# A change to a kernel

A Trainium2 kernel in Tile. Each change is traced through the code before it is run; then its result is given, and at the end why.

## The inputs

From the reference program:

~~~python
D_MODEL = 1024
BATCH = 1
SEQ = 256
DEPTH = 2
DEC_BATCH = 8
DEC_SEQ = 8
PAST_LEN = 2048
PAGE_SIZE = 128
N_MIXERS = 2
N_LAYERS_A = (DEPTH + 1) // 2
N_LAYERS_B = DEPTH // 2
EPS = 1e-6
D_A = 2 * D_MODEL
G_A = 8
DG_A = D_A // G_A
CHUNK_A = 128
H_B = 8
DK_B = D_MODEL // 8
DV_B = 2 * D_MODEL // H_B
D_B = H_B * DV_B
QK_B = 2 * H_B * DK_B
PROJ_B = QK_B + 2 * D_B + 2 * H_B
CONV_B = 4
CHUNK_B = 64
F_BIAS_INIT = 3.0
D_FF = 2816
CONV_F = 3
kernel_name = "hybrid_gmlp_mlstm_convffn_step"
_drawn_inputs = setup_inputs
def setup_inputs(seed: int = 0) -> dict:
    key = jax.random.key(seed)
    ks = jax.random.split(key, 32)
    def nrm(k, shape, scale):
        return jax.random.normal(k, shape, jnp.float32) * scale
    return {
        "x_prompt": nrm(ks[0], (BATCH, SEQ, D_MODEL), 1.0),
        "x_sample": nrm(ks[1], (DEC_BATCH, DEC_SEQ, D_MODEL), 1.0),
        "state_mlstm_C": nrm(ks[2], (N_LAYERS_B, DEC_BATCH, H_B, DK_B, DV_B), 0.1),
        "state_mlstm_n": nrm(ks[3], (N_LAYERS_B, DEC_BATCH, H_B, DK_B), 0.5),
        "state_mlstm_m": nrm(ks[4], (N_LAYERS_B, DEC_BATCH, H_B), 1.0),
        "state_mlstm_conv": nrm(ks[5], (N_LAYERS_B, DEC_BATCH, CONV_B - 1, QK_B), 1.0),
        "state_ffn_conv": nrm(ks[6], (DEPTH, DEC_BATCH, CONV_F - 1, D_FF), 1.0),
        "norm_mix_g": 1.0 + nrm(ks[7], (DEPTH, D_MODEL), 0.02),
        "norm_ffn_g": 1.0 + nrm(ks[8], (DEPTH, D_MODEL), 0.02),
        "final_norm_g": 1.0 + nrm(ks[9], (D_MODEL,), 0.02),
        "a_w_in": nrm(ks[10], (N_LAYERS_A, D_MODEL, 2 * D_A), D_MODEL ** -0.5),
        "a_ln_g": 1.0 + nrm(ks[11], (N_LAYERS_A, D_A), 0.02),
        "a_ln_b": nrm(ks[12], (N_LAYERS_A, D_A), 0.02),
        "a_w_s": nrm(ks[13], (N_LAYERS_A, G_A, CHUNK_A, CHUNK_A), CHUNK_A ** -0.5),
        "a_b_s": 1.0 + nrm(ks[14], (N_LAYERS_A, G_A, CHUNK_A), 0.1),
        "a_w_out": nrm(ks[15], (N_LAYERS_A, D_A, D_MODEL), D_A ** -0.5),
        "b_w_in": nrm(ks[16], (N_LAYERS_B, D_MODEL, PROJ_B), D_MODEL ** -0.5),
        "b_conv_w": nrm(ks[17], (N_LAYERS_B, CONV_B, QK_B), CONV_B ** -0.5),
        "b_conv_b": nrm(ks[18], (N_LAYERS_B, QK_B), 0.02),
        "b_bias_i": nrm(ks[19], (N_LAYERS_B, H_B), 0.1),
        "b_bias_f": F_BIAS_INIT + nrm(ks[20], (N_LAYERS_B, H_B), 0.5),
        "b_gn_g": 1.0 + nrm(ks[21], (N_LAYERS_B, D_B), 0.02),
        "b_w_out": nrm(ks[22], (N_LAYERS_B, D_B, D_MODEL), D_B ** -0.5),
        "f_w_up": nrm(ks[23], (DEPTH, D_MODEL, 2 * D_FF), D_MODEL ** -0.5),
        "f_conv_w": nrm(ks[24], (DEPTH, CONV_F, D_FF), CONV_F ** -0.5),
        "f_conv_b": nrm(ks[25], (DEPTH, D_FF), 0.02),
        "f_w_down": nrm(ks[26], (DEPTH, D_FF, D_MODEL), D_FF ** -0.5),
    }
def setup_inputs(seed=0):
    import zlib
    import numpy as np
    out = dict(_drawn_inputs(seed))
    spreads = {}
    factors = {'final_norm_g': 2.845, 'a_ln_g': 2.909, 'a_ln_b': 2.906, 'b_gn_g': 6.943, 'f_conv_b': 3.72}
    for name, (base, spread) in spreads.items():
        noise = np.random.default_rng([zlib.crc32(name.encode()), seed]).standard_normal(out[name].shape)
        drawn = base * np.exp(spread * noise) if base else spread * noise
        out[name] = __import__('jax').numpy.asarray(drawn.astype(out[name].dtype))
    for name, factor in factors.items():
        out[name] = (out[name] * factor).astype(out[name].dtype)
    return out
~~~

## The kernel

This version passes the check below. Parts that the changes do not touch are left out, as marked.

~~~python
from contextlib import ExitStack, contextmanager
import numpy as np
import concourse.bass as bass
import concourse.bacc as bacc
import concourse.tile as tile
from concourse import mybir
from concourse.bass_utils import run_bass_kernel_spmd
F32 = mybir.dt.float32
F32R = mybir.dt.float32r
AF = mybir.ActivationFunctionType
ALU = mybir.AluOpType
MULT, ADD, SUB, MAX = ALU.mult, ALU.add, ALU.subtract, ALU.max
P = 128
EPS = 1e-6
TP = 256
NB, NS = 8, 8
T = TP + NB * NS
D = 1024
KD = D // P
DA = 2048
KA = DA // P
NH = 8
DK = 128
DV = 256
DFF = 2816
KF = DFF // P
CW = DV + 2
V_MIX, V_FFN, V_FIN, V_GN, V_LG, V_LB, V_CB, V_FB, V_FW, V_CW = 0, 16, 32, 40, 56, 72, 88, 104, 148, 280
NVEC = V_CW + 64
class Net:
    def __init__(self, nc, tc, I, O):
        self.nc, self.tc, self.I, self.O = nc, tc, I, O
    def pin(self, ins):
        self.tc.keep_in_program_order(ins)
    def mm(self, out, lhsT, rhs, start, stop):
        self.pin(self.nc.tensor.matmul(out, lhsT, rhs, start=start, stop=stop))
    def tr(self, out, in_, ident):
        self.pin(self.nc.tensor.transpose(out, in_, ident))
    def tr_some(self, out, in_, ident):
        self.pin(self.nc.tensor.matmul(out, in_, ident, start=True, stop=True, is_transpose=True))
    def mm3(self, out, ah, al, bh, bl, start, stop):
        self.mm(out, ah, bh, start, False)
        self.mm(out, ah, bl, False, False)
        self.mm(out, al, bh, False, stop)
    def weights(self):
        I = self.I
        q = []
        def add(w, b, *groups, k0=0):
            for kn in groups:
                q.append((w, b, k0, kn))
                k0 += kn
# ... lines 52 to 57 left out
        def ffn(l):
            for b in range(2 * KF):
                add(I["f_up"][l], b, 8)
            for b in range(KD):
                add(I["f_dn"][l], b, 8, 7, 7)
# ... lines 63 to 81 left out
    AHEAD, SPLIT_AHEAD = 4, 1
    EARLY_OUT = {(4, 5): (0, 1), (5, 3): (2,), (5, 5): (3, 4), (6, 3): (5,), (6, 5): (6, 7)}
    def prefetch(self, n, m):
        nc = self.nc
        while len(self.loaded) < min(n, len(self.wq)):
            w, b, k0, kn = self.wq[len(self.loaded)]
            raw = self.wraw.tile([P, 8, P], F32, tag="raw", name="raw")
            nc.sync.dma_start(raw[:, :kn, :], w[b, :, k0:k0 + kn, :])
            self.loaded.append(raw)
        while len(self.halved) < min(m, len(self.wq)):
# ... lines 92 to 94 left out
            wh = self.wsp.tile([P, 8, P], F32R, tag="wh", name="wh")
            wl = self.wsp.tile([P, 8, P], F32R, tag="wl", name="wl")
# ... lines 97 to 106 left out
    def behind_split(self):
        with self.tc.issue_after(self.last_split.ins), self.tc.issue_after(self.last_low.ins):
            yield
    def take(self):
        i = self.used
        self.prefetch(i + 1 + self.AHEAD, i + 1 + self.SPLIT_AHEAD)
        self.used += 1
        wl = self.halved[i]
        self.halved[i] = None
        return wl, self.wq[i][3]
    def chunk(self, ps, rhs, first, last):
        (wh, wl), kn = self.take()
        for k in range(kn):
            xh, xl = rhs(k)
            self.mm(ps[:, :T], wh[:, k, :], xh, first and k == 0, False)
            self.mm(ps[:, :T], wh[:, k, :], xl, False, False)
            self.mm(ps[:, :T], wl[:, k, :], xh, False, last and k == kn - 1)
    def block(self, kt, rhs):
        ps = self.psm.tile([P, 512], F32, tag="pm", name="pm")
        done = 0
        while done < kt:
            kn = self.wq[self.used][3]
            self.chunk(ps, lambda k: rhs(done + k), done == 0, done + kn == kt)
            done += kn
        return ps
    def vec(self, c):
        return self.vecs[:, c:c + 1]
    def norm_block(self, m, gcol):
        nc = self.nc
        x = self.xT[:, m, :]
        g = self.vec(gcol + m)
        nc.scalar.activation(self.xh[:, m, :], x, AF.Copy, scale=g)
        nc.vector.scalar_tensor_tensor(self.xl[:, m, :], x, g, self.xh[:, m, :].bitcast(F32), op0=MULT, op1=SUB)
    def square_block(self, m, keep=False):
        nc = self.nc
        x = self.xT[:, m, :]
        if m == 0:
            self.acc = self.tp.tile([P, T], F32, tag="acc", name="acc", bufs=2)
            nc.scalar.activation(self.acc, x, AF.Square)
        else:
            self.sq = self.tp.tile([P, T], F32, tag="sq", name="sq", bufs=2)
            nc.scalar.activation(self.sq, x, AF.Square)
            if not keep:
                nc.vector.tensor_tensor(self.acc, self.acc, self.sq, op=ADD)
    @staticmethod
    def spread(x):
        return x.rearrange("p (g d s) -> p g d s", g=4, d=2)
    @staticmethod
    def twice(x):
        return x.rearrange("p (g s) -> p g s", g=4).unsqueeze(2).to_broadcast([P, 4, 2, 16])
    def tokens(self, a, t):
        return a[:, (0, P, T - P)[t]:(P, TP, T)[t]]
    def norm_cols(self, parts=None, twice=False):
        nc = self.nc
        parts = parts or [self.acc]
        pc = self.psa.tile([P, 512], F32, tag="pa", name="pc")
        pv = pc[:, 0:6].rearrange("p (t e) -> p t e", e=2)
        if twice:
            acc2 = self.tp.tile([P, P], F32, tag="acc2", name="acc2", bufs=1)
            nc.vector.tensor_copy(self.spread(acc2), self.twice(self.acc[:, TP:]))
        for t in range(3):
            for i, a in enumerate(parts):
                a_t = acc2 if twice and t == 2 else self.tokens(a, t)
                self.mm(pv[:, t, :], a_t, self.ones[:, :2], i == 0, i == len(parts) - 1)
        rc = self.tp.tile([P, 3], F32, tag="rc", name="rc", bufs=2)
        ms = self.tp.tile([P, 3], F32, tag="ms", name="ms", bufs=2)
        nc.vector.tensor_scalar(ms, pv[:, :, 0], 1.0 / D, EPS, op0=MULT, op1=ADD)
        nc.gpsimd.tensor_tensor(rc, ms, self.mhalf.to_broadcast([P, 3]), op=ALU.pow)
        self.rc, self.rc_twice = rc, twice
    def norm_row(self):
        nc = self.nc
        dg = self.tp.tile([P, T], F32, tag="sq", name="dg", bufs=2)
        pb = self.psa.tile([P, 512], F32, tag="pa", name="pb")
        for t in range(2):
            nc.vector.tensor_scalar(dg[:, t * P:(t + 1) * P], self.ident, self.rc[:, t:t + 1], None, op0=MULT)
        if self.rc_twice:
            nc.vector.tensor_scalar(dg[:, TP:].rearrange("p (g s) -> p g s", g=4), self.spread(self.ident)[:, :, 0, :],
                                    self.rc[:, 2:3], None, op0=MULT)
        else:
            nc.vector.tensor_scalar(dg[:, TP:], self.ident[:, 64:], self.rc[:, 2:3], None, op0=MULT)
        self.mm(pb[:, :T], self.ones, dg, True, True)
        rb = self.tp.tile([P, T], F32, tag="rb", name="rb", bufs=1)
        nc.scalar.copy(rb, pb[:, :T])
        self.rb = rb
    def x_rhs(self, k):
        return self.xh[:, k, :], self.xl[:, k, :]
    def residual(self, m, ps):
        x = self.xT[:, m, :]
        self.nc.vector.tensor_tensor(x, ps[:, :T], x, op=ADD)
    def residual_norm(self, m, ps, gcol):
        self.residual(m, ps)
        self.norm_block(m, gcol)
        self.square_block(m)
    def split(self, yh, yl, y):
        self.nc.scalar.copy(yh, y)
        self.nc.vector.tensor_tensor(yl, y, yh.bitcast(F32), op=SUB)
    def layer_a(self):
        nc, tc, I, O = self.nc, self.tc, self.I, self.O
        with tc.tile_pool(name="ya", bufs=1) as yp, tc.tile_pool(name="la", bufs=1) as lp:
            yh = yp.tile([P, KA, T], F32R, name="yh_a")
            yl = yp.tile([P, KA, T], F32R, name="yl_a")
            v = lp.tile([P, 3, DA], F32, name="v_a")
            st = lp.tile([P, 3, 4, 6], F32, name="st_a")
            mv = lp.tile([P, 3, 2], F32, name="mv_a")
            ws = lp.tile([P, NH, P], F32, name="ws_a")
            wss = lp.tile([P, NH, 64], F32, name="wss_a")
            bs = lp.tile([P, NH, P], F32, name="bs_a")
            rsum = lp.tile([P, NH, P], F32, name="rs_a")
            trit = lp.tile([P, P], F32, name="trit")
            bdt = lp.tile([P, 64], F32, name="bdt")
            pvt = {}
            def load_ws():
                nc.sync.dma_start(ws, I["a_ws"])
                nc.sync.dma_start(trit, I["trit"])
                nc.gpsimd.memset(wss[:64], 0.0)
                nc.sync.dma_start(wss[64:], I["a_wss"])
                nc.sync.dma_start(bdt[64:], I["bdt"])
                nc.sync.dma_start(bs, I["a_bs"].to_broadcast([P, NH, P]))
                nc.gpsimd.tensor_tensor(ws, ws, trit.unsqueeze(1).to_broadcast([P, NH, P]), op=MULT)
                nc.gpsimd.tensor_tensor(wss[64:], wss[64:], bdt[64:].unsqueeze(1).to_broadcast([64, NH, 64]), op=MULT)
            def row_sums():
                for i in range(2):
                    pr = self.psa.tile([P, 512], F32, tag="pa", name="pr")
                    self.mm(pr, self.ones, ws[:, 4 * i:4 * i + 4, :], True, True)
                    nc.scalar.copy(rsum[:, 4 * i:4 * i + 4, :].rearrange("p g t -> p (g t)"), pr)
            def v_nat(b, vT):
                q, c = b // 4, b % 4
                if c == 0:
                    pvt[q] = [self.psa.tile([P, 512], F32, tag="pa", name="pvt") for _ in range(3)]
                for t in range(3):
                    self.tr(pvt[q][t][:, c * P:(c + 1) * P], self.tokens(vT, t), self.ident)
                if c == 3:
                    for t in range(3):
                        vv = v[:, t, q * 512:(q + 1) * 512]
                        nc.scalar.activation(vv, pvt[q][t], AF.Gelu_apprx_tanh, scale=self.rc[:, t:t + 1])
                        nc.vector.bn_stats(st[:, t, q, :], vv)
            prev = None
            for b in range(16):
# ... lines 245 to 258 left out
                prev = lp.tile([P, T], F32, tag="vT", name="vT", bufs=2)
                nc.vector.tensor_copy(prev, ps[:, :T])
            ve = lp.tile([P, 3], F32, name="ve_a")
            rs = lp.tile([P, 3], F32, name="rstd_a")
            def v_stats():
                for t in range(3):
                    nc.vector.bn_aggr(mv[:, t, :], st[:, t])
                nc.vector.tensor_scalar(ve, mv[:, :, 1], EPS, None, op0=ADD)
                nc.gpsimd.tensor_tensor(rs, ve, self.mhalf.to_broadcast([P, 3]), op=ALU.pow)
                nc.vector.scalar_tensor_tensor(ve, mv[:, :, 0], -1.0, rs, op0=MULT, op1=MULT)
            def normalise(q):
                for t in range(3):
                    vv = v[:, t, q * 512:(q + 1) * 512]
                    nc.scalar.activation(vv, vv, AF.Identity, scale=rs[:, t:t + 1], bias=ve[:, t:t + 1])
            def v_rows(q):
                cs = slice(q * 512, (q + 1) * 512)
                gB = lp.tile([P, 512], F32, tag="gB", name="gB", bufs=2)[64:]
                bB = lp.tile([P, 512], F32, tag="bB", name="bB", bufs=2)[64:]
                nc.sync.dma_start(gB, I["a_ln_g"][:, cs].to_broadcast([64, 512]))
                nc.sync.dma_start(bB, I["a_ln_b"][:, cs].to_broadcast([64, 512]))
                nc.vector.tensor_tensor(gB, gB, v[64:, 2, cs], op=MULT)
                nc.vector.tensor_tensor(bB, bB, gB, op=ADD)
                nc.sync.dma_start(O["chunk_v"][:, cs], bB)
            us = {}
            def mix(b):
                g = b // 2
                pm = self.psa.tile([P, 512], F32, tag="pa", name="pmix")
# ... lines 286 to 288 left out
                b2 = lp.tile([P, 1, P], F32, tag="b2", name="b2", bufs=2)
                nc.vector.scalar_tensor_tensor(b2, rsum[:, g:g + 1, :], self.vec(V_LB + b), bs[:, g:g + 1, :], op0=MULT, op1=ADD)
                y = self.tp.tile([P, T], F32, tag="yf", name="y_a", bufs=2)
# ... lines 292 to 301 left out
            for b in range(16):
# ... lines 303 to 306 left out
                t = lp.tile([P, T], F32, tag="ur", name="ur", bufs=2)
                nc.vector.tensor_tensor(t, ps[:, :T], self.rb, op=MULT)
                u = lp.tile([P, T], F32, tag="u", name="u", bufs=6)
# ... lines 310 to 324 left out
    def ffn(self, l, gnext):
        nc, tc, I, O = self.nc, self.tc, self.I, self.O
        NPAD = 2 + TP + 10 * NB
        NC = NPAD - 2
        with tc.tile_pool(name=f"yf{l}", bufs=1) as yp, tc.tile_pool(name=f"lf{l}", bufs=1) as lp:
            yh = yp.tile([P, KF, T], F32R, name=f"yh_f{l}")
            yl = yp.tile([P, KF, T], F32R, name=f"yl_f{l}")
            stt = lp.tile([P, KF, 16], F32, name=f"fst{l}")
            nst = lp.tile([P, KF, 18], F32, name=f"fns{l}")
            nc.sync.dma_start(stt, I["f_state"][l])
            pads = []
            for i in range(3):
                pd = lp.tile([P, NPAD], F32, name=f"fpad{l}_{i}")
# ... lines 338 to 340 left out
            def conv(b, ps):
# ... lines 342 to 349 left out
                cv = lp.tile([P, NC], F32, tag="cv", name="fcv", bufs=3)
# ... lines 351 to 354 left out
                gl = lp.tile([P, T], F32, tag="gl", name="fgl", bufs=4)
# ... lines 356 to 359 left out
            def gate(b, ps):
                gl = gls.pop(b)
                y = self.tp.tile([P, T], F32, tag="yf", name="y_f", bufs=2)
                nc.vector.tensor_tensor(y, ps[:, :T], self.rb, op=MULT)
                nc.vector.tensor_tensor(y, y, gl, op=MULT)
                self.split(yh[:, b, :], yl[:, b, :], y)
# ... lines 366 to 386 left out
    def final(self, block, lp):
        nc, O = self.nc, self.O
        pts = {}
        def to_rows(m, xg):
            q, c = m // 4, m % 4
            if c == 0:
                pts[q] = [self.psa.tile([P, 512], F32, tag="pa", name="pyt") for _ in range(2)] + \
                    [self.psm.tile([P, 512], F32, tag="pm", name="pyt2")] if q else \
                    [self.psa.tile([P, 512], F32, tag="pa", name="pyt") for _ in range(3)]
            for t in range(3):
                self.tr(pts[q][t][:, c * P:(c + 1) * P], self.tokens(xg, t), self.ident)
        prev = None
        for m in range(KD):
# ... lines 400 to 404 left out
            prev = lp.tile([P, T], F32, tag="cv", name="xg", bufs=3)
            nc.scalar.activation(prev, self.xT[:, m, :], AF.Copy, scale=self.vec(V_FIN + m))
        pc = self.psm.tile([P, 512], F32, tag="pm", name="pc")
        pv = pc[:, 0:6].rearrange("p (t e) -> p t e", e=2)
        rc = self.tp.tile([P, 3], F32, tag="rc", name="rcf", bufs=2)
        ms = self.tp.tile([P, 3], F32, tag="ms", name="msf", bufs=2)
# ... lines 411 to 417 left out
        for t in range(3):
            ps, n = (slice(0, P), P) if t < 2 else (slice(64, P), 64)
            y = lp.tile([P, D], F32, tag="yo", name="yo", bufs=3)
# ... lines 421 to 423 left out
    def layer_b(self):
        nc, tc, I, O = self.nc, self.tc, self.I, self.O
        mm, mm3 = self.mm, self.mm3
        NPAD = 3 + TP + 11 * NB
        NC = NPAD - 3
        KSC = DK ** -0.5
        with ExitStack() as ctx:
            lp = ctx.enter_context(tc.tile_pool(name="lb", bufs=1))
            stt = lp.tile([P, 16, 24], F32, name="bst")
            nst = lp.tile([P, 16, 27], F32, name="bns")
            n0 = lp.tile([P, NH, NB], F32, name="n0")
            nS = lp.tile([P, NH, NB], F32, name="nS")
            nP = lp.tile([P, NH], F32, name="nP")
            gnh = lp.tile([P, 16], F32, name="gnh")
            colsT = lp.tile([P, 3, 96], F32, name="cols")
            X = lp.tile([P, 392], F32R, name="X")
            sel = lp.tile([P, NH, P], F32R, name="sel")
            mk = lp.tile([P, NB + 5], F32, name="mk")
            mxb = lp.tile([P, 64], F32, name="mxb")
            gm = lp.tile([P, 4, NH], F32, name="gm")
            mo = lp.tile([8, 9], F32, name="mo")
            mkr = lp.tile([P, NB], F32R, name="mkr")
            pads = []
            for i in range(3):
                pd = lp.tile([P, NPAD], F32, name=f"bpad{i}")
                nc.gpsimd.memset(pd[:, 0:3], 0.0)
                pads.append(pd)
            def seg(x):
                return x.rearrange("p (b s) -> p b s", s=NS)
            spread, twice = self.spread, self.twice
            def gates(rp):
                bif = rp.tile([40, 1 + NB], F32, name="bif")
                rst = rp.tile([40, 2, T], F32, name="rst")
                selr = rp.tile([40, NH, P], F32, name="selr")
                RS = rp.tile([P, T], F32, name="RS")
                RS2 = rp.tile([P, P], F32, name="RS2")
# ... lines 460 to 470 left out
                def row(name, n=T):
                    return rp.tile([8, n], F32, name=name)
                b, m, aM, g = [row("g" + str(i)) for i in range(4)]
                zi, az = [rp.tile([40, T], F32, name=n) for n in ("zi", "az")]
# ... lines 475 to 478 left out
                pg = self.psm.tile([P, 512], F32, tag="pm", name="pg")
# ... lines 480 to 483 left out
                gr = rp.tile([64, T], F32, name="gr")
                nc.scalar.copy(gr, pg[64:, :T])
                nc.vector.tensor_tensor(gr, pg[:64, :T], gr, op=ADD)
                self.norm_cols(twice=True)
                p0 = self.block(KD, self.x_rhs)
                self.norm_row()
                nc.vector.tensor_tensor(zi, gr[:40], self.rb[:40, :], op=MULT)
                qk_epi(0, 0, p0)
                nc.vector.tensor_scalar(zi, zi, bif[:, 0:1], None, op0=ADD)
                nc.vector.scalar_tensor_tensor(az, z, -1.0, z, op0=MULT, op1=MAX)
                nc.scalar.activation(az, az, AF.Exp, scale=-1.0)
                nc.scalar.activation(az, az, AF.Ln, bias=1.0)
                qk_epi(0, 1, self.block(KD, self.x_rhs))
# ... lines 497 to 507 left out
                ML = M[:, TP + NS - 1::NS]
# ... lines 509 to 526 left out
                pt = self.psa.tile([P, 512], F32, tag="pa", name="pt")
# ... lines 528 to 534 left out
            S = [dict() for _ in range(NH)]
            Y = {}
            def qk_epi(h, j, ps):
                s = S[h]
                blk = j * NH + h
                pd = pads[(2 * h + j) % 3]
                ps_ = pd[:, 259:].rearrange("p (b e) -> p b e", e=11)
                nc.gpsimd.tensor_copy(ps_[:, :, 0:3], stt[:, blk, :].rearrange("p (b e) -> p b e", e=3))
                nc.vector.tensor_tensor(pd[:, 3:259], ps[:, :TP], self.rb[:, :TP], op=MULT)
                nc.vector.tensor_tensor(ps_[:, :, 3:11], seg(ps[:, TP:T]), seg(self.rb[:, TP:]), op=MULT)
                nc.gpsimd.tensor_copy(nst[:, blk, 0:24].rearrange("p (b e) -> p b e", e=3), ps_[:, :, 8:11])
                nc.gpsimd.tensor_copy(nst[:, blk, 24:27], pd[:, 256:259])
                cv = lp.tile([P, NC], F32, tag="cv", name="bcv", bufs=2)
                w = V_CW + blk
                nc.scalar.activation(cv, pd[:, 0:NC], AF.Identity, scale=self.vec(w), bias=self.vec(V_CB + blk))
                for i in (1, 2, 3):
                    nc.vector.scalar_tensor_tensor(cv, pd[:, i:i + NC], self.vec(w + 16 * i), cv, op0=MULT, op1=ADD)
                th = lp.tile([P, NC], F32, tag="th", name="bth", bufs=2)
                nc.scalar.activation(th, cv, AF.Tanh, scale=0.5)
                qs = lp.tile([P, T], F32, tag="qs", name="qs", bufs=2)
                nc.vector.scalar_tensor_tensor(qs[:, :TP], th[:, :TP], 1.0, cv[:, :TP], op0=ADD, op1=MULT)
                tv, c_ = [x[:, 256:].rearrange("p (b e) -> p b e", e=11)[:, :, 3:11] for x in (th, cv)]
                nc.vector.scalar_tensor_tensor(seg(qs[:, TP:T]), tv, 1.0, c_, op0=ADD, op1=MULT)
                nm = "kh" if j else "qh"
                n = P if j else TP
                hh = lp.tile([P, n], F32R, tag=nm, name=nm, bufs=1)
                ll = lp.tile([P, n], F32R, tag=nm + "l", name=nm + "l", bufs=1)
                if j:
                    s["ks"] = lp.tile([P, P], F32, tag="ks", name="ks", bufs=1)
                    nc.scalar.copy(spread(s["ks"]), twice(qs[:, TP:T]))
                self.split(hh, ll, qs[:, :n])
                s["qk"[j]] = (qs, hh, ll)
            def v_epi(h, j, ps):
                vT = lp.tile([P, 384], F32, tag="vT", name="vTb", bufs=2)
                nc.scalar.copy(vT[:, :TP], ps[:, :TP])
                nc.scalar.copy(spread(vT[:, TP:]), twice(ps[:, TP:T]))
                S[h].setdefault("vT", []).append(vT)
            def scores(h):
                s = S[h]
                q, qh, ql = s["q"]
                k, kh, kl = s["k"]
                pb = self.psa.tile([P, 512], F32, tag="pa", name="pMb")
                mm(pb[:, :392], sel[:, h, :], X, True, True)
                sc = self.psa.tile([P, 512], F32, tag="pa", name="psc")
                mm3(sc[:, :TP], kh, kl, qh, ql, True, True)
                mm(sc[:, TP:384], k[:, P:TP], q[:, P:TP], True, True)
                mm(sc[:, 384:448], s["ks"], q[:, TP:T], True, True)
                dec = hp.tile([P, NB], F32, tag="dec", name="dec", bufs=2)
                nc.vector.tensor_copy(dec, pb[:, 384:392])
                Qd = Qz.rearrange("p (g i r) -> p g i r", g=4, i=2)[:, :, :, :NS]
                nc.vector.scalar_tensor_tensor(Qd, q[:, TP:T].rearrange("p (g i t) -> p g i t", g=4, i=2), 0.5,
                                               pb[:, T:384].rearrange("p (g i t) -> p g i t", g=4, i=2), op0=MULT, op1=MULT)
                w = hp.tile([P, 448], F32, tag="w", name="w", bufs=1)
                nc.vector.scalar_tensor_tensor(w[:, 384:], pb[:, TP:T], colsT[:, 2, h:h + 1], mxb, op0=SUB, op1=MAX)
                for (o, c0, t) in ((0, 0, 0), (TP, P, 1)):
                    nc.scalar.activation(w[:, o:o + TP - c0], pb[:, c0:TP], AF.Exp, scale=-1.0, bias=colsT[:, t, h:h + 1])
                nc.scalar.activation(w[:, 384:], w[:, 384:], AF.Exp, scale=-1.0)
                for o in (0, TP):
                    nc.gpsimd.affine_select(w[:, o:o + P], w[:, o:o + P], pattern=[[1, P]], compare_op=ALU.is_ge, fill=0.0,
                                            base=0, channel_multiplier=-1)
                Pf = hp.tile([P, 448], F32, tag="Pf", name="Pf", bufs=1)
                Ph = hp.tile([P, 384], F32R, tag="Ph", name="Ph", bufs=1)
                Pl = hp.tile([P, 384], F32R, tag="Pl", name="Pl", bufs=1)
                Pr = hp.tile([P, 64], F32R, tag="Pr", name="Pr", bufs=1)
                nc.vector.scalar_tensor_tensor(Pf, sc[:, :448], 0.25 * KSC, w, op0=MULT, op1=MULT)
                self.split(Ph, Pl, Pf[:, :384])
                nc.vector.tensor_scalar(Pr, Pf[:, 384:], mk[:, NB:NB + 1], None, op0=MULT)
                nc.vector.tensor_tensor(spread(Ps)[:, :, 0, :], Pf[:, 384:].rearrange("p (g s) -> p g s", g=4),
                                        Pr.bitcast(F32).rearrange("p (g s) -> p g s", g=4), op=SUB)
                s["P"] = (Ph, Pl, dec)
            def v_nat(h):
                s = S[h]
                pv = [self.psa.tile([P, 512], F32, tag="pa", name="pv") for _ in range(2)]
                dsts = [pv[t // 2][:, (t % 2) * DV:] for t in range(3)]
                for t in range(3):
                    for e in range(2):
                        self.tr(dsts[t][:, e * P:(e + 1) * P], s["vT"][e][:, t * P:(t + 1) * P], self.ident)
                for t in (2, 0, 1):
                    dst = dsts[t]
                    sc = self.rc[:, t:t + 1]
                    nc.scalar.activation(vh[:, t, :DV], dst[:, :DV], AF.Copy, scale=sc)
                    nc.vector.scalar_tensor_tensor(vl[:, t, :DV], dst[:, :DV], sc, vh[:, t, :DV].bitcast(F32), op0=MULT, op1=SUB)
            def k_nat(h):
                s = S[h]
                ks = s["k"][0]
                pk = self.psa.tile([P, 512], F32, tag="pa", name="pk")
                for t in range(3):
                    self.tr(pk[:, t * P:(t + 1) * P], ks[:, t * P:(t + 1) * P] if t < 2 else s["ks"], self.ident)
                kgh = hp.tile([P, 2, P], F32R, tag="kgh", name="kgh", bufs=1)
                kgl = hp.tile([P, 2, P], F32R, tag="kgl", name="kgl", bufs=1)
                kr = hp.tile([P, 2, P], F32R, tag="kr", name="kr", bufs=1)
                kz = hp.tile([P, 2, P], F32R, tag="kz", name="kz", bufs=1)
                src = pk[:, 2 * P:3 * P]
                for i in range(2):
                    nc.vector.tensor_scalar(kr[:, i, :], src, gm[:, 2 + i, h:h + 1], None, op0=MULT)
                    nc.vector.scalar_tensor_tensor(kz[:, i, :], src, gm[:, i, h:h + 1], kr[:, i, :].bitcast(F32), op0=MULT, op1=SUB)
                for t in range(2):
                    g = colsT[:, t, 32 + h:33 + h]
                    src = pk[:, t * P:(t + 1) * P]
                    nc.scalar.activation(kgh[:, t, :], src, AF.Copy, scale=g)
                    nc.vector.scalar_tensor_tensor(kgl[:, t, :], src, g, kgh[:, t, :].bitcast(F32), op0=MULT, op1=SUB)
                s["kg"] = (kgh, kgl, kz)
            def state_in(h):
                S[h]["C"] = []
                for i in range(4):
                    C0 = hp.tile([P, 2, CW], F32, tag="C0", name="C0", bufs=8)
                    nc.sync.dma_start(C0, I["C0"][h, :, 2 * i:2 * i + 2, :])
                    S[h]["C"].append(C0)
            def inter(h):
                s = S[h]
                s["num2"] = self.psa.tile([P, 512], F32, tag="pa", name="num")
                for i in range(2):
                    for g in range(4):
                        mm(s["num2"][32 * g:32 * g + 32, :CW], Qz[:, 80 * g + 32 * i:80 * g + 32 * i + 32], s["C"][g][:, i, :],
                           i == 0, False)
            def state_sample(h):
                s = S[h]
                kz = s["kg"][2]
                s["pcs"] = [self.psa.tile([P, 512], F32, tag="pa", name="pcs") for _ in range(4)]
                for i in range(2):
                    for v in (vh, vl):
                        for g in range(4):
                            r = slice(32 * g, 32 * g + 32)
                            mm(s["pcs"][g][:, i * DV:(i + 1) * DV], kz[r, i, :], v[r, 2, :DV], v is vh, v is vl)
            def state_out(h, g):
                s = S[h]
                dec, C0, pcs = s["P"][2], s["C"][g], s["pcs"][g]
                for u in range(2):
                    b = 2 * g + u
                    nc.vector.scalar_tensor_tensor(C0[:, u, :DV], C0[:, u, :DV], dec[:, b:b + 1], pcs[:, u * DV:(u + 1) * DV],
                                                   op0=MULT, op1=ADD)
                nc.sync.dma_start(O["Cs"][h, :, 2 * g:2 * g + 2, :], C0[:, :, :DV])
            def numer(h):
                s = S[h]
                Ph, Pl, dec = s["P"]
                num = [self.psa.tile([P, 512], F32, tag="pa", name="num") for _ in range(2)] + [s["num2"]]
                d = num[2][:, :CW]
                mm(d, Ps, vh[:, 2, :], False, False)
                mm(d, Ps, vl[:, 2, :], False, True)
                d = num[0][:, :CW]
                mm3(d, Ph[:, 0:P], Pl[:, 0:P], vh[:, 0, :], vl[:, 0, :], True, True)
                d = num[1][:, :CW]
                mm3(d, Ph[:, P:TP], Pl[:, P:TP], vh[:, 0, :], vl[:, 0, :], True, False)
                mm3(d, Ph[:, TP:384], Pl[:, TP:384], vh[:, 1, :], vl[:, 1, :], False, True)
                s["num"] = num
            def stats(h):
                s = S[h]
                num, mv, dn = s.pop("num"), mvs[h % 2], dns[h % 2]
                bst = hp.tile([P, 3, 6], F32, tag="bstat", name="bstat", bufs=1)
# ... lines 684 to 687 left out
                rd = hp.tile([P, 3], F32, tag="rd", name="rd", bufs=1)
                nc.vector.tensor_tensor(rd, dn, colsT[:, :, 64 + h], op=MAX)
                nc.vector.reciprocal(rd, rd)
                t1 = hp.tile([P, 3], F32, tag="t1", name="t1", bufs=1)
                nc.vector.tensor_tensor(t1, mv[:, :, 1], rd, op=MULT)
                nc.vector.tensor_tensor(t1, t1, rd, op=MULT)
                nc.vector.tensor_scalar(t1, t1, EPS, None, op0=ADD)
                sl = hp.tile([P, 3], F32, tag="sl", name="sl", bufs=1)
                nc.gpsimd.tensor_tensor(sl, t1, self.mhalf.to_broadcast([P, 3]), op=ALU.pow)
                nc.vector.tensor_tensor(sl, sl, rd, op=MULT)
                nb = hp.tile([P, 3], F32, tag="nb", name="nb", bufs=1)
                nc.vector.scalar_tensor_tensor(nb, mv[:, :, 0], -1.0, sl, op0=MULT, op1=MULT)
                for t in range(3):
                    nc.scalar.activation(hn[:, t, :], num[t][:, :DV], AF.Identity, scale=sl[:, t:t + 1], bias=nb[:, t:t + 1])
            def state_prompt(h):
                s = S[h]
                kgh, kgl, kz = s["kg"]
                dec = s["P"][2]
                pc = self.psa.tile([P, 512], F32, tag="pa", name="pCp")
                for t in range(2):
                    mm3(pc[:, :CW], kgh[:, t, :], kgl[:, t, :], vh[:, t, :], vl[:, t, :], t == 0, t == 1)
                for i in range(2):
                    mm(pc[:, 264:272], kz[:, i, :], mkr, i == 0, i == 1)
                Cp = hp.tile([P, DV], F32, tag="Cp", name="Cp", bufs=1)
                nc.scalar.copy(Cp, pc[:, :DV])
                nc.sync.dma_start(O["Cp"][h], Cp)
                nc.scalar.copy(nP[:, h:h + 1], pc[:, DV:DV + 1])
                nc.vector.tensor_tensor(nS[:, h, :], n0[:, h, :], dec, op=MULT)
                nc.vector.tensor_tensor(nS[:, h, :], nS[:, h, :], pc[:, 264:272], op=ADD)
            def o_epi(h, j, ps):
                o = lp.tile([P, T], F32, tag="ob", name="o_b", bufs=1)
                nc.vector.tensor_tensor(o, ps[:, :T], self.rb, op=MULT)
                th = lp.tile([P, T], F32, tag="tho", name="th_o", bufs=4)
                nc.scalar.activation(th, o, AF.Tanh, scale=0.5)
                S[h].setdefault("o", []).append(th)
            def finish(h):
                s = S[h]
                yh = hp.tile([P, 2, T], F32R, tag="yhb", name="yhb", bufs=6)
                yl = hp.tile([P, 2, T], F32R, tag="ylb", name="ylb", bufs=6)
                for e in range(2):
                    pt = self.psa.tile([P, 512], F32, tag="pa", name="phn")
# ... lines 729 to 732 left out
                    y = self.tp.tile([P, T], F32, tag="yf", name="y_b", bufs=2)
# ... lines 734 to 738 left out
            def early(h, r):
                for m in self.EARLY_OUT.get((h, r), ()):
                    self.residual(m, self.block(8, lambda k: Y[k]))
            with tc.tile_pool(name="rows", bufs=1) as rp:
                second = gates(rp)
            hp = ctx.enter_context(tc.tile_pool(name="hb", bufs=1))
            vh = hp.tile([P, 3, CW], F32R, name="vh")
            vl = hp.tile([P, 3, CW], F32R, name="vl")
            Qz = hp.tile([P, 4 * 80], F32, name="Qz")
            Ps = hp.tile([P, P], F32R, name="Ps")
            hn = hp.tile([P, 3, DV], F32, name="hn")
# ... lines 750 to 755 left out
            for i in range(2):
                dns.append(hp.tile([P, 3], F32, name=f"dn{i}"))
                mvs.append(hp.tile([P, 3, 2], F32, name=f"mv{i}"))
            def blk():
                return self.block(KD, self.x_rhs)
            part, done = {}, {}
            def begin(m):
                part[m] = self.psm.tile([P, 512], F32, tag="pm", name="pm")
                n = self.wq[self.used][3]
                self.chunk(part[m], lambda k: Y[8 + k], True, False)
                done[m] = 8 + n
            def hand_over(h):
                inter(h)
                state_sample(h)
                for g in (0, 1):
                    state_out(h, g)
            def close(h):
                for g in (2, 3):
                    state_out(h, g)
                numer(h)
                state_prompt(h)
            state_in(0)
# ... lines 778 to 838 left out
            nc.sync.dma_start(O["nP"], nP)
            nc.sync.dma_start(O["nS"], nS)
            for m in range(KD):
                ps = part.get(m)
# ... lines 843 to 847 left out
    def run(self):
        nc, tc, I, O = self.nc, self.tc, self.I, self.O
        with tc.tile_pool(name="const", bufs=1) as cp, tc.tile_pool(name="xp", bufs=1) as xp, \
                tc.tile_pool(name="wraw", bufs=4) as wraw, tc.tile_pool(name="wsp", bufs=3) as wsp, \
                tc.tile_pool(name="tp", bufs=2) as tp, \
                tc.tile_pool(name="psm", bufs=3, space=bass.MemoryType.PSUM) as psm, \
                tc.tile_pool(name="psa", bufs=5, space=bass.MemoryType.PSUM) as psa:
            self.wraw, self.wsp, self.tp, self.psm, self.psa = wraw, wsp, tp, psm, psa
            self.xT = xp.tile([P, KD, T], F32, name="xT")
            self.xh = xp.tile([P, KD, T], F32R, name="xh")
            self.xl = xp.tile([P, KD, T], F32R, name="xl")
            self.vecs = cp.tile([P, NVEC], F32, name="vecs")
            self.ident = cp.tile([P, P], F32, name="ident")
            self.ones = cp.tile([P, P], F32, name="ones")
            self.mhalf = cp.tile([P, 1], F32, name="mhalf")
            self.weights()
            nc.vector.memset(self.mhalf, -0.5)
            warm = cp.tile([P, 1], F32, name="warm")
            nc.scalar.activation(warm, self.mhalf, AF.Gelu_apprx_tanh)
            nc.vector.memset(self.ones, 1.0)
            pw = psa.tile([P, 512], F32, tag="pa", name="pw")
# ... lines 869 to 883 left out
def _blocks(w, order=None):
    K, N = w.shape
    b = w.reshape(K // P, P, N // P, P).transpose(2, 1, 0, 3)
    return np.ascontiguousarray(b if order is None else b[order])
def _cols(v):
    return v.reshape(-1, P).T
def _lay_out(i):
# ... lines 891 to 900 left out
    a["a_wss"] = np.ascontiguousarray(np.tile(ws[:, :NS, :NS].transpose(2, 0, 1), (NB, 1, NB)))
# ... lines 902 to 925 left out
    C = i["state_mlstm_C"][0]
# ... lines 927 to 949 left out
    tok = s // 32 * 16 + s % 16
    low, odd = s // 16 % 2, s // 8 % 2
    a["blk"] = np.concatenate([tok[:, None] // NS == np.arange(NB)[None, :], np.stack(
        [low, 1 - odd, odd, (1 - odd) * low, odd * low], axis=1)], axis=1).astype(f)
    a["mxb"] = np.where((tok[:, None] // NS == q[None, :] // NS) & (tok[:, None] <= q[None, :]), f(-1e30), f(1e4))
    return a
_OUTS = dict(y=(T, D), chunk_v=(64, DA), f_state=(2, P, KF, 18), b_state=(P, 16, 27), Cp=(NH, P, DV),
             Cs=(NH, P, NB, DV), nP=(P, NH), nS=(P, NH, NB), m=(8, 9))
def kernel(**inputs):
    arrays = _lay_out({k: np.asarray(v) for k, v in inputs.items()})
    nc = bacc.Bacc("TRN2", target_bir_lowering=False, num_devices=1)
    I = {k: nc.dram_tensor("in_" + k, v.shape, F32, kind="ExternalInput").ap() for k, v in arrays.items()}
    O = {k: nc.dram_tensor("out_" + k, s, F32, kind="ExternalOutput").ap() for k, s in _OUTS.items()}
# ... lines 963 to 978 left out
~~~

## The check

Each version is built for the chip and then run in the instruction-level simulator with its race detector on. The run must end, and the outputs must be finite and agree with the reference within bounds. A version can fail by a data race, a semaphore race, a deadlock, NaN or inf, wrong values, a read of memory that it has not written, or a refusal by the build. The simulator fills memory that was never written with NaN and refuses most reads of bytes that still belong to an earlier tile. Tile gives a tile its slot at its first write; tiles of one tag take their slots in the order in which the code first writes them, while other ready work may be reordered; a deadlock over slots is found when the kernel is built. The race detector takes semaphore waits and drains, with what follows from them, as order. Queue order serves between TensorE's matmuls and transposes, except in the row-tile case below; on another engine it does not order a compute instruction's write after an earlier compute instruction's read, whatever the distance. It also counts as data races, when nothing orders them, two engines on one PSUM bank and 32-partition quadrant, reads included; two matmuls from different row tiles of one tiling mode into one bank and quadrant; and two Pool instructions in which different Q7 cores both read or both write the same 16 partitions, the cores being counted from each operand's start partition. A wait on an engine's compute instruction covers its earlier compute instructions. Most reads of SBUF or PSUM bytes last written under another tensor's name are refused, padding included.

## Change 1, to the kernel above

~~~diff
--- before.py
+++ after.py
@@ -12,6 +12,7 @@
 MULT, ADD, SUB, MAX = ALU.mult, ALU.add, ALU.subtract, ALU.max
 P = 128
 EPS = 1e-6
+TINY = 1e-37
 TP = 256
 NB, NS = 8, 8
 T = TP + NB * NS
@@ -156,34 +157,37 @@
         return x.rearrange("p (g s) -> p g s", g=4).unsqueeze(2).to_broadcast([P, 4, 2, 16])
     def tokens(self, a, t):
         return a[:, (0, P, T - P)[t]:(P, TP, T)[t]]
-    def norm_cols(self, parts=None, twice=False):
+    def norm_cols(self, parts=None):
         nc = self.nc
         parts = parts or [self.acc]
         pc = self.psa.tile([P, 512], F32, tag="pa", name="pc")
         pv = pc[:, 0:6].rearrange("p (t e) -> p t e", e=2)
-        if twice:
-            acc2 = self.tp.tile([P, P], F32, tag="acc2", name="acc2", bufs=1)
-            nc.vector.tensor_copy(self.spread(acc2), self.twice(self.acc[:, TP:]))
         for t in range(3):
             for i, a in enumerate(parts):
-                a_t = acc2 if twice and t == 2 else self.tokens(a, t)
-                self.mm(pv[:, t, :], a_t, self.ones[:, :2], i == 0, i == len(parts) - 1)
+                self.mm(pv[:, t, :], self.tokens(a, t), self.ones[:, :2], i == 0, i == len(parts) - 1)
         rc = self.tp.tile([P, 3], F32, tag="rc", name="rc", bufs=2)
         ms = self.tp.tile([P, 3], F32, tag="ms", name="ms", bufs=2)
         nc.vector.tensor_scalar(ms, pv[:, :, 0], 1.0 / D, EPS, op0=MULT, op1=ADD)
         nc.gpsimd.tensor_tensor(rc, ms, self.mhalf.to_broadcast([P, 3]), op=ALU.pow)
-        self.rc, self.rc_twice = rc, twice
+        self.rc = rc
+    def norm_twice(self):
+        nc = self.nc
+        acc2 = self.tp.tile([P, P], F32, tag="acc2", name="acc2", bufs=1)
+        nc.scalar.copy(self.spread(acc2), self.twice(self.acc[:, TP:]))
+        pc = self.psa.tile([P, 512], F32, tag="pa", name="pc2")
+        self.mm(pc[:, 0:2], acc2, self.ones[:, :2], True, True)
+        ms = self.tp.tile([P, 1], F32, tag="ms2", name="ms2", bufs=1)
+        rc = self.tp.tile([P, 1], F32, tag="rc2", name="rc2", bufs=1)
+        nc.vector.tensor_scalar(ms, pc[:, 0:1], 1.0 / D, EPS, op0=MULT, op1=ADD)
+        nc.gpsimd.tensor_tensor(rc, ms, self.mhalf, op=ALU.pow)
+        self.rc2 = rc
     def norm_row(self):
         nc = self.nc
         dg = self.tp.tile([P, T], F32, tag="sq", name="dg", bufs=2)
         pb = self.psa.tile([P, 512], F32, tag="pa", name="pb")
         for t in range(2):
             nc.vector.tensor_scalar(dg[:, t * P:(t + 1) * P], self.ident, self.rc[:, t:t + 1], None, op0=MULT)
-        if self.rc_twice:
-            nc.vector.tensor_scalar(dg[:, TP:].rearrange("p (g s) -> p g s", g=4), self.spread(self.ident)[:, :, 0, :],
-                                    self.rc[:, 2:3], None, op0=MULT)
-        else:
-            nc.vector.tensor_scalar(dg[:, TP:], self.ident[:, 64:], self.rc[:, 2:3], None, op0=MULT)
+        nc.vector.tensor_scalar(dg[:, TP:], self.ident[:, 64:], self.rc[:, 2:3], None, op0=MULT)
         self.mm(pb[:, :T], self.ones, dg, True, True)
         rb = self.tp.tile([P, T], F32, tag="rb", name="rb", bufs=1)
         nc.scalar.copy(rb, pb[:, :T])
@@ -433,15 +437,16 @@
             nst = lp.tile([P, 16, 27], F32, name="bns")
             n0 = lp.tile([P, NH, NB], F32, name="n0")
             nS = lp.tile([P, NH, NB], F32, name="nS")
-            nP = lp.tile([P, NH], F32, name="nP")
             gnh = lp.tile([P, 16], F32, name="gnh")
             colsT = lp.tile([P, 3, 96], F32, name="cols")
             X = lp.tile([P, 392], F32R, name="X")
             sel = lp.tile([P, NH, P], F32R, name="sel")
-            mk = lp.tile([P, NB + 5], F32, name="mk")
+            mk = lp.tile([P, NB + 6], F32, name="mk")
             mxb = lp.tile([P, 64], F32, name="mxb")
             gm = lp.tile([P, 4, NH], F32, name="gm")
             mo = lp.tile([8, 9], F32, name="mo")
+            decs = lp.tile([P, NH, NB], F32, name="decs")
+            nPS = lp.tile([P, NH, 16], F32, name="nPS")
             mkr = lp.tile([P, NB], F32R, name="mkr")
             pads = []
             for i in range(3):
@@ -484,11 +489,13 @@
                 gr = rp.tile([64, T], F32, name="gr")
                 nc.scalar.copy(gr, pg[64:, :T])
                 nc.vector.tensor_tensor(gr, pg[:64, :T], gr, op=ADD)
-                self.norm_cols(twice=True)
+                self.norm_cols()
                 p0 = self.block(KD, self.x_rhs)
                 self.norm_row()
+                self.norm_twice()
                 nc.vector.tensor_tensor(zi, gr[:40], self.rb[:40, :], op=MULT)
                 qk_epi(0, 0, p0)
+                state_in(0)
                 nc.vector.tensor_scalar(zi, zi, bif[:, 0:1], None, op0=ADD)
                 nc.vector.scalar_tensor_tensor(az, z, -1.0, z, op0=MULT, op1=MAX)
                 nc.scalar.activation(az, az, AF.Exp, scale=-1.0)
@@ -579,8 +586,8 @@
                 mm3(sc[:, :TP], kh, kl, qh, ql, True, True)
                 mm(sc[:, TP:384], k[:, P:TP], q[:, P:TP], True, True)
                 mm(sc[:, 384:448], s["ks"], q[:, TP:T], True, True)
-                dec = hp.tile([P, NB], F32, tag="dec", name="dec", bufs=2)
-                nc.vector.tensor_copy(dec, pb[:, 384:392])
+                dec = decs[:, h, :]
+                nc.scalar.copy(dec, pb[:, 384:392])
                 Qd = Qz.rearrange("p (g i r) -> p g i r", g=4, i=2)[:, :, :, :NS]
                 nc.vector.scalar_tensor_tensor(Qd, q[:, TP:T].rearrange("p (g i t) -> p g i t", g=4, i=2), 0.5,
                                                pb[:, T:384].rearrange("p (g i t) -> p g i t", g=4, i=2), op0=MULT, op1=MULT)
@@ -598,9 +605,10 @@
                 Pr = hp.tile([P, 64], F32R, tag="Pr", name="Pr", bufs=1)
                 nc.vector.scalar_tensor_tensor(Pf, sc[:, :448], 0.25 * KSC, w, op0=MULT, op1=MULT)
                 self.split(Ph, Pl, Pf[:, :384])
-                nc.vector.tensor_scalar(Pr, Pf[:, 384:], mk[:, NB:NB + 1], None, op0=MULT)
-                nc.vector.tensor_tensor(spread(Ps)[:, :, 0, :], Pf[:, 384:].rearrange("p (g s) -> p g s", g=4),
-                                        Pr.bitcast(F32).rearrange("p (g s) -> p g s", g=4), op=SUB)
+                nc.scalar.activation(Pr, Pf[:, 384:], AF.Copy, scale=mk[:, NB + 5:NB + 6])
+                nc.vector.scalar_tensor_tensor(spread(Ps)[:, :, 0, :], Pf[:, 384:].rearrange("p (g s) -> p g s", g=4),
+                                               mk[:, NB:NB + 1], Pr.bitcast(F32).rearrange("p (g s) -> p g s", g=4),
+                                               op0=MULT, op1=ADD)
                 s["P"] = (Ph, Pl, dec)
             def v_nat(h):
                 s = S[h]
@@ -611,7 +619,7 @@
                         self.tr(dsts[t][:, e * P:(e + 1) * P], s["vT"][e][:, t * P:(t + 1) * P], self.ident)
                 for t in (2, 0, 1):
                     dst = dsts[t]
-                    sc = self.rc[:, t:t + 1]
+                    sc = self.rc[:, t:t + 1] if t < 2 else self.rc2
                     nc.scalar.activation(vh[:, t, :DV], dst[:, :DV], AF.Copy, scale=sc)
                     nc.vector.scalar_tensor_tensor(vl[:, t, :DV], dst[:, :DV], sc, vh[:, t, :DV].bitcast(F32), op0=MULT, op1=SUB)
             def k_nat(h):
@@ -622,12 +630,11 @@
                     self.tr(pk[:, t * P:(t + 1) * P], ks[:, t * P:(t + 1) * P] if t < 2 else s["ks"], self.ident)
                 kgh = hp.tile([P, 2, P], F32R, tag="kgh", name="kgh", bufs=1)
                 kgl = hp.tile([P, 2, P], F32R, tag="kgl", name="kgl", bufs=1)
-                kr = hp.tile([P, 2, P], F32R, tag="kr", name="kr", bufs=1)
                 kz = hp.tile([P, 2, P], F32R, tag="kz", name="kz", bufs=1)
                 src = pk[:, 2 * P:3 * P]
                 for i in range(2):
-                    nc.vector.tensor_scalar(kr[:, i, :], src, gm[:, 2 + i, h:h + 1], None, op0=MULT)
-                    nc.vector.scalar_tensor_tensor(kz[:, i, :], src, gm[:, i, h:h + 1], kr[:, i, :].bitcast(F32), op0=MULT, op1=SUB)
+                    nc.scalar.activation(kz[:, i, :], src, AF.Copy, scale=gm[:, i, h:h + 1])
+                    nc.vector.scalar_tensor_tensor(kz[:, i, :], src, gm[:, 2 + i, h:h + 1], kz[:, i, :].bitcast(F32), op0=MULT, op1=ADD)
                 for t in range(2):
                     g = colsT[:, t, 32 + h:33 + h]
                     src = pk[:, t * P:(t + 1) * P]
@@ -637,7 +644,7 @@
             def state_in(h):
                 S[h]["C"] = []
                 for i in range(4):
-                    C0 = hp.tile([P, 2, CW], F32, tag="C0", name="C0", bufs=8)
+                    C0 = lp.tile([P, 2, CW], F32, tag="C0", name="C0", bufs=8)
                     nc.sync.dma_start(C0, I["C0"][h, :, 2 * i:2 * i + 2, :])
                     S[h]["C"].append(C0)
             def inter(h):
@@ -687,14 +694,10 @@
                     nc.scalar.activation(dn[:, t:t + 1], num[t][:, DV:DV + 1], AF.Abs)
                 rd = hp.tile([P, 3], F32, tag="rd", name="rd", bufs=1)
                 nc.vector.tensor_tensor(rd, dn, colsT[:, :, 64 + h], op=MAX)
-                nc.vector.reciprocal(rd, rd)
-                t1 = hp.tile([P, 3], F32, tag="t1", name="t1", bufs=1)
-                nc.vector.tensor_tensor(t1, mv[:, :, 1], rd, op=MULT)
-                nc.vector.tensor_tensor(t1, t1, rd, op=MULT)
-                nc.vector.tensor_scalar(t1, t1, EPS, None, op0=ADD)
+                nc.vector.scalar_tensor_tensor(rd, rd, EPS, rd, op0=MULT, op1=MULT)
+                nc.vector.scalar_tensor_tensor(rd, rd, TINY, mv[:, :, 1], op0=MAX, op1=ADD)
                 sl = hp.tile([P, 3], F32, tag="sl", name="sl", bufs=1)
-                nc.gpsimd.tensor_tensor(sl, t1, self.mhalf.to_broadcast([P, 3]), op=ALU.pow)
-                nc.vector.tensor_tensor(sl, sl, rd, op=MULT)
+                nc.gpsimd.tensor_tensor(sl, rd, self.mhalf.to_broadcast([P, 3]), op=ALU.pow)
                 nb = hp.tile([P, 3], F32, tag="nb", name="nb", bufs=1)
                 nc.vector.scalar_tensor_tensor(nb, mv[:, :, 0], -1.0, sl, op0=MULT, op1=MULT)
                 for t in range(3):
@@ -702,18 +705,15 @@
             def state_prompt(h):
                 s = S[h]
                 kgh, kgl, kz = s["kg"]
-                dec = s["P"][2]
                 pc = self.psa.tile([P, 512], F32, tag="pa", name="pCp")
                 for t in range(2):
                     mm3(pc[:, :CW], kgh[:, t, :], kgl[:, t, :], vh[:, t, :], vl[:, t, :], t == 0, t == 1)
                 for i in range(2):
-                    mm(pc[:, 264:272], kz[:, i, :], mkr, i == 0, i == 1)
+                    mm(pc[:, DV + 8:DV + 16], kz[:, i, :], mkr, i == 0, i == 1)
                 Cp = hp.tile([P, DV], F32, tag="Cp", name="Cp", bufs=1)
                 nc.scalar.copy(Cp, pc[:, :DV])
                 nc.sync.dma_start(O["Cp"][h], Cp)
-                nc.scalar.copy(nP[:, h:h + 1], pc[:, DV:DV + 1])
-                nc.vector.tensor_tensor(nS[:, h, :], n0[:, h, :], dec, op=MULT)
-                nc.vector.tensor_tensor(nS[:, h, :], nS[:, h, :], pc[:, 264:272], op=ADD)
+                nc.scalar.copy(nPS[:, h, :], pc[:, DV:DV + 16])
             def o_epi(h, j, ps):
                 o = lp.tile([P, T], F32, tag="ob", name="o_b", bufs=1)
                 nc.vector.tensor_tensor(o, ps[:, :T], self.rb, op=MULT)
@@ -774,7 +774,6 @@
                     state_out(h, g)
                 numer(h)
                 state_prompt(h)
-            state_in(0)
             scores(0)
             k_nat(0)
             v_nat(0)
@@ -836,7 +835,9 @@
             for g in range(4):
                 state_out(h, g)
             begin(2)
-            nc.sync.dma_start(O["nP"], nP)
+            nc.gpsimd.tensor_tensor(nS, n0, decs, op=MULT)
+            nc.gpsimd.tensor_tensor(nS, nS, nPS[:, :, 8:], op=ADD)
+            nc.sync.dma_start(O["nP"], nPS[:, :, 0])
             nc.sync.dma_start(O["nS"], nS)
             for m in range(KD):
                 ps = part.get(m)
@@ -949,8 +950,9 @@
     a["sel"] = sel
     tok = s // 32 * 16 + s % 16
     low, odd = s // 16 % 2, s // 8 % 2
+    sign = 1 - 2 * low
     a["blk"] = np.concatenate([tok[:, None] // NS == np.arange(NB)[None, :], np.stack(
-        [low, 1 - odd, odd, (1 - odd) * low, odd * low], axis=1)], axis=1).astype(f)
+        [low, (1 - odd) * sign, odd * sign, (1 - odd) * low, odd * low, sign], axis=1)], axis=1).astype(f)
     a["mxb"] = np.where((tok[:, None] // NS == q[None, :] // NS) & (tok[:, None] <= q[None, :]), f(-1e30), f(1e4))
     return a
 _OUTS = dict(y=(T, D), chunk_v=(64, DA), f_state=(2, P, KF, 18), b_state=(P, 16, 27), Cp=(NH, P, DV),
~~~

### Trace

1. The hunks, in order.
- `TINY = 1e-37`: a new constant.
- `norm_cols` loses `twice`; the new `norm_twice` uses `acc2`, a `pa` bank `pc2`, and tags `ms2`, `rc2`; `norm_row` keeps one form of `dg[:, TP:]`.
- `lp` drops `nP`, widens `mk` to NB+6, and gains `decs` [P,8,8] and `nPS` [P,8,16].
- `gates` calls `norm_twice()` and `state_in(0)`.
- `scores`: `dec` is copied into `decs` by ScalarE; `Pr` and `Ps` are formed with a sign column.
- `v_nat`: scale `rc2` for t=2.
- `k_nat`: `kr` is removed and `kz` is updated in place.
- `state_in`: tag `C0` (bufs=8) moves from `hp` to `lp`.
- `stats`: a new formula for `sl`.
- `state_prompt`: one copy `nPS[:, h, :] <- pc[:, DV:DV + 16]`.
- The old `state_in(0)` is removed.
- Tail: `nS` is computed on GpSimd, and `O["nP"]` is stored from `nPS[:, :, 0]`.
- `_lay_out`: `blk` has 14 columns, and columns 9 and 10 carry `sign`.

2. Norm path. Does layer B still get the right scales? `tokens(a, 2)` is columns 192:320, so partitions 64..127 of `rc[:, 2]` are the samples. `ident[:, 64:]` picks exactly those partitions for `dg[:, TP:]`. `rc2` is the old `twice` column: `acc2` is written whole by `spread` (4×2×16 = 128 columns), `pc[:, 0:2]` is written by the matmul, and only `pc[:, 0:1]` is read. `acc` has its own tag and `norm_row` takes `sq`, so `self.acc` is intact. `pc2` is read once and released, which leaves the five `pa` slots free of a cycle. The GpSimd `pow` reads only SBUF, each partition to itself. The scales are unchanged.

3. `C0` in `lp`. Can the earlier load block? Head 0 takes 4 of the 8 slots inside `gates`, and `lp` is open there, while `hp` is not yet. The write order of the tag is unchanged. Space: 8 × 2×258×4 = 16512 bytes per partition are now live beside pool `rows`. In the `hb` phase the sum is the same, less `kr` (1024 bytes) and plus `decs` and `nPS` (768 bytes). The tiles of `rows` are partly left out, so the total cannot be formed and this stays open as a possible refusal.

4. `dec`. `pb` is now read by ScalarE at 384:392 and by VectorE for `Qd` and `w[:, 384:]`. The Trainium skill, "PSUM — Partial Sum Buffer", states that two engines on one bank and quadrant collide even when both read. Tile serializes same-bank pairs of engines within one tile, and all these reads are of the one tile `pb`. `decs[:, h, :]` is written before `state_out` reads it, one slice per head, all 8 by the tail. No race here.

5. `Ps`. Column NB+5 is `sign`, and column NB is `low`. For low=0: `Pr = r(Pf)` and `Ps = 0 + r(Pf)`, the high part. For low=1: `Pr = -r(Pf)` and `Ps = Pf - r(Pf)`, the low part. The old code gave `Pf` rounded and `Pf - r(Pf)`, the same values. The load of `mk` is left out, and the host array has 8+6 = 14 columns against the tile's NB+6.

6. `kz`. The lines that build `gm` from `mk` are left out. By the column order, `gm[:, i]` now carries `sign` and `gm[:, 2+i]` carries `low`. For low=0: `kz = r(src·g)` plus 0. For low=1: `-r(src·g) + src·g`. Both match the old split. The ScalarE write and the VectorE in-place update are on one tile and carry a tracked dependency. The update has one PSUM input and one SBUF input starting at partition 0, which is legal.

7. `stats`. Old: `sl = (var/d² + EPS)^-0.5 / d` with d = max(dn, col), which equals `(var + EPS·d²)^-0.5`. New: `rd = (d·EPS)·d`, then `max(rd, TINY) + var`, then pow -0.5. The algebra agrees, and `TINY` keeps the base above zero.

8. `state_prompt`, head 0. Which columns of `pc` are written before the new copy?
- `mm3(pc[:, :CW], ...)` with CW = 258 writes columns 0..257, six matmuls.
- `mm(pc[:, DV + 8:DV + 16], kz[:, i, :], mkr, ...)` writes columns 264..271, as before.
- `nc.scalar.copy(nPS[:, h, :], pc[:, DV:DV + 16])` reads columns 256..271.
Columns 258..263 (6 columns, 24 bytes per partition) are written by neither group. Does the `start` flag of either group fill them? The Trainium skill, "PSUM — Partial Sum Buffer", states that a first matmul clears only the written-bits of the bank, and that bytes it does not address keep their old data. So these bytes hold what the slot's previous tenant left. The old code read only `pc[:, DV:DV + 1]` and `pc[:, 264:272]`, both inside the written ranges.

9. Who wrote those bytes last? Tag `pa` has five banks. In `close(0)` the tiles just before `pCp` are `num2`, four `pcs` and two `num`. Each `pcs[g]` is written at `i * DV:(i + 1) * DV` for i = 0, 1, that is columns 0..511, and `pMb`, `psc`, `pv` and `pk` also cover 258..263. A `num` tile writes only up to 257 and leaves an older tenant's bytes there. Whichever bank `pCp` gets, columns 258..263 were last written under another tile's name. The check refuses such a read, padding included, and it does not matter that `nPS[:, h, 2:8]` is never used later. The read happens on every schedule, first at h=0 and again for heads 1 to 7.

10. Tail. `nS = n0·decs` and then `+ nPS[:, :, 8:]` are two GpSimd instructions on SBUF, all operands from partition 0, so each core keeps its own 16 partitions. `nPS[:, :, 8:]` corresponds to `pc[:, 264:272]`, the right values. `nc.sync.dma_start(O["nP"], nPS[:, :, 0])` has a last dim of step 16 with count 8. The Trainium skill, "DMA: Bandwidth & Descriptors", says such a pattern lowers to one descriptor per element, here 128×8 = 1024, far below 65,535 per engine. It describes the pattern as slow, not illegal. Whether the builder refuses it is not settled by the printed lines, and a refusal would come before any simulation.

11. Weighing. Two build refusals are possible but unproven: SBUF space in `gates` (step 3) and the strided store (step 10). The fault of steps 8 and 9 is certain from the printed lines on every schedule and is met in the first `state_prompt`. The forecast is that the simulator refuses the ScalarE read of `pc[:, 258:264]` as bytes of an earlier tile.

Verdict before the run: it reads memory that it has not written, or goes out of bounds (chance of passing: 6 in 100).

### Result

The version read memory that it had not written, or went out of bounds.

~~~text
RuntimeError: Attempt to read data for psum tensor pCp_5327 (id: 154) accessed memory that's potentially conflicting with
  - pcs_5224 (line 660, 
~~~

## Trying a fix

Steps 8 and 9 found this. `pCp_5327` is the `pc` of `state_prompt`; `pcs_5224` (line 660), cut after the comma, is the earlier tenant whose bytes remain in columns 258..263. A repair must make the range of the single `nPS` copy wholly written.

~~~diff
--- before.py
+++ after.py
@@ -447,5 +447,5 @@
             mo = lp.tile([8, 9], F32, name="mo")
             decs = lp.tile([P, NH, NB], F32, name="decs")
-            nPS = lp.tile([P, NH, 16], F32, name="nPS")
+            nPS = lp.tile([P, NH, 10], F32, name="nPS")
             mkr = lp.tile([P, NB], F32R, name="mkr")
             pads = []
@@ -710,9 +710,9 @@
                     mm3(pc[:, :CW], kgh[:, t, :], kgl[:, t, :], vh[:, t, :], vl[:, t, :], t == 0, t == 1)
                 for i in range(2):
-                    mm(pc[:, DV + 8:DV + 16], kz[:, i, :], mkr, i == 0, i == 1)
+                    mm(pc[:, CW:CW + 8], kz[:, i, :], mkr, i == 0, i == 1)
                 Cp = hp.tile([P, DV], F32, tag="Cp", name="Cp", bufs=1)
                 nc.scalar.copy(Cp, pc[:, :DV])
                 nc.sync.dma_start(O["Cp"][h], Cp)
-                nc.scalar.copy(nPS[:, h, :], pc[:, DV:DV + 16])
+                nc.scalar.copy(nPS[:, h, :], pc[:, DV:CW + 8])
             def o_epi(h, j, ps):
                 o = lp.tile([P, T], F32, tag="ob", name="o_b", bufs=1)
@@ -837,5 +837,5 @@
             begin(2)
             nc.gpsimd.tensor_tensor(nS, n0, decs, op=MULT)
-            nc.gpsimd.tensor_tensor(nS, nS, nPS[:, :, 8:], op=ADD)
+            nc.gpsimd.tensor_tensor(nS, nS, nPS[:, :, 2:], op=ADD)
             nc.sync.dma_start(O["nP"], nPS[:, :, 0])
             nc.sync.dma_start(O["nS"], nS)
~~~

The first group writes columns 0..257 and the second 258..265, so the copy of 256..265 has no gap; `nPS[:, :, 2:]` is the sample part. The groups stay disjoint and sequential in one bank, and the start at byte 1032 remains a multiple of 8. `nPS` shrinks by 192 bytes per partition. The remaining risk is a value fault in `gm`, whose lines are left out, or a race in a later stage that the refusal hid. Chance of passing: 84 in 100.

The patched version passed the check.

The run confirms that closing the gap at columns 258..263 was enough and that the outputs agree with the reference; the patched version was not run on a chip. It cures the fault, gives up nothing of the change and adds no order. "A repair must make the range of the single `nPS` copy wholly written" is too strict: two copies, each inside a written range, would also do.

## Why change 1 failed

The rule is the check's: most reads of bytes last written under another tensor's name are refused, this ScalarE copy among them, even if the values are never used. Before the change, each read of the tile, `pc[:, :DV]`, `pc[:, DV:DV + 1]` and `pc[:, 264:272]`, stayed inside a written range.

Only the checker objects: the stale bytes land in `nPS[:, h, 2:8]`, and the failing version uses only columns 0 and 8..15.

The trace in hindsight. Step 8 decided it, though its "The old code read only `pc[:, DV:DV + 1]` and `pc[:, 264:272]`" leaves out the copy of `pc[:, :DV]` into `Cp`, also inside the written range. Step 3's sum for the `hb` phase is incomplete: `nP`, `t1` and the two `dec` slots also go, `mk` grows by a column, and `ms2` and `rc2` are added.

Step 9 has two false details. "In `close(0)` the tiles just before `pCp` are `num2`, four `pcs` and two `num`": `close` allocates only the two `num` before `pCp`; `num2` and `pcs` come from `hand_over`. "`pv` and `pk` also cover 258..263": the second `pv` holds only `dsts[2]`, columns 0..255. Its "first at h=0" rested on left-out call order, and steps 5 and 6 on the left-out `mk` load and `gm` lines.

The first result settles both doubts about a refusal, space (step 3) and the strided `O["nP"]` store (step 10): the version built and ran. The patched version keeps `C0` in `lp` and that store, and its pass bears out the values of steps 5 and 6.

To carry over. When several narrow reads of a PSUM tile are merged into one wider copy, list the columns that instructions write under that tile's own name, here its matmuls, and check that the copy's range has no gap, even where the gap's values are never used.
